# A change to a kernel

A Trainium2 kernel in raw Bass. Each change is traced through the code before it is run; then its result is given, and at the end why.

## The inputs

From the reference program:

~~~python
D_MODEL = 1024
BATCH = 1
SEQ = 1024
DEPTH = 1
SB_HEADS = 8
SB_HEAD_DIM = D_MODEL // SB_HEADS
SB_WIDTH = SB_HEADS * SB_HEAD_DIM
SB_BLOCK = 128
HG_HEADS = 8
HG_KEY_DIM = 128
HG_VAL_DIM = D_MODEL // HG_HEADS
HG_KEY_WIDTH = HG_HEADS * HG_KEY_DIM
HG_VAL_WIDTH = HG_HEADS * HG_VAL_DIM
HG_CHUNK = 64
N_BRANCHES = 2
RMS_EPS = 1e-6
IN_WIDTHS = (SB_WIDTH, SB_WIDTH, SB_WIDTH, SB_WIDTH,
             HG_KEY_WIDTH, HG_KEY_WIDTH, HG_VAL_WIDTH, HG_VAL_WIDTH,
             N_BRANCHES * D_MODEL)
IN_WIDTH = sum(IN_WIDTHS)
kernel_name = "hybrid_stickbreak_hgrn2_gated"
_drawn_inputs = setup_inputs
def setup_inputs(seed: int = 0) -> dict:
    key = jax.random.key(seed)
    ks = jax.random.split(key, 11)
    f32 = jnp.float32
    x = jax.random.normal(ks[0], (BATCH, SEQ, D_MODEL), f32)
    norm_g = 1.0 + 0.02 * jax.random.normal(ks[1], (DEPTH, D_MODEL), f32)
    w_in = jax.random.normal(ks[2], (DEPTH, D_MODEL, IN_WIDTH), f32) * D_MODEL ** -0.5
    b_gate = 0.1 * jax.random.normal(ks[3], (DEPTH, N_BRANCHES * D_MODEL), f32)
    lb_logits = 0.5 * jax.random.normal(ks[4], (DEPTH + 1, HG_HEADS, HG_KEY_DIM), f32)
    hg_norm_g = 1.0 + 0.02 * jax.random.normal(ks[5], (DEPTH, HG_HEADS, HG_VAL_DIM), f32)
    w_sb_proj = jax.random.normal(ks[6], (DEPTH, SB_WIDTH, D_MODEL), f32) * SB_WIDTH ** -0.5
    w_hg_proj = jax.random.normal(ks[7], (DEPTH, HG_VAL_WIDTH, D_MODEL), f32) * HG_VAL_WIDTH ** -0.5
    w_out = jax.random.normal(ks[8], (DEPTH, D_MODEL, D_MODEL), f32) * D_MODEL ** -0.5
    final_norm_g = 1.0 + 0.02 * jax.random.normal(ks[9], (D_MODEL,), f32)
    return {"x": x, "norm_g": norm_g, "w_in": w_in, "b_gate": b_gate, "lb_logits": lb_logits,
            "hg_norm_g": hg_norm_g, "w_sb_proj": w_sb_proj, "w_hg_proj": w_hg_proj,
            "w_out": w_out, "final_norm_g": final_norm_g}
def setup_inputs(seed=0):
    import zlib
    import numpy as np
    out = dict(_drawn_inputs(seed))
    spreads = {}
    factors = {'norm_g': 4.786,
     'b_gate': 4.224,
     'lb_logits': 3.246,
     'hg_norm_g': 8.0,
     'final_norm_g': 2.849}
    for name, (base, spread) in spreads.items():
        noise = np.random.default_rng([zlib.crc32(name.encode()), seed]).standard_normal(out[name].shape)
        drawn = base * np.exp(spread * noise) if base else spread * noise
        out[name] = __import__('jax').numpy.asarray(drawn.astype(out[name].dtype))
    for name, factor in factors.items():
        out[name] = (out[name] * factor).astype(out[name].dtype)
    return out
~~~

## The kernel

This version passes the check below. Parts that the changes do not touch are left out, as marked.

~~~python
from contextlib import ExitStack
import concourse.bass as bass
from concourse import mybir
F32 = mybir.dt.float32
F32R = mybir.dt.float32r
BF16 = mybir.dt.bfloat16
I32 = mybir.dt.int32
ACT = mybir.ActivationFunctionType
ALU = mybir.AluOpType
P = 128
D = 1024
S = 1024
KT = D // P
NT = S // P
HEADS = 8
HALF = S // 2
SLOTS = 16
EPS = 1e-6
SB_SCALE = float(P) ** -0.5
LEVELS = 7
MASKED = 5
IDENT_MADE = 2
CONSTANTS = 9 + 2 * MASKED
SBUF_BASE = 16512
SB_Q, SB_K, SB_V, SB_Z, HG_Q, HG_F, HG_I, HG_Z, GATES = range(9)
HEAD_PANELS = (SB_Q, SB_K, HG_Q, HG_F, SB_Z, HG_Z, SB_V, HG_I)
PANEL_SLOT = (0, 1, 0, 1, 0, 1, 2, 3)
GATE_STEP = HEADS
N_GATE_PANELS = 2 * D // P
N_HEAD_PANELS = HEADS * len(HEAD_PANELS)
SB_PANEL0 = N_HEAD_PANELS + N_GATE_PANELS
HG_PANEL0 = SB_PANEL0 + D // P
OUT_PANEL0 = HG_PANEL0 + D // P
TAIL_SLOT0 = 10 * SLOTS
HEAD_SPLITS = {0: 1, 2: 2, 4: 3, 6: 4, 8: 5, 9: 6, 10: 7, 12: 8}
GATE_SPLITS = {0: 1, 2: 2, 4: 3, 6: 4, 8: 5, 10: 6, 12: 7, 14: 8}
START_ORDER = (0, 2, 1, 3) + tuple(range(4, SLOTS))
OUT_COLUMNS = (0, 2, 3, 1, 4, 5, 6, 7)
QK_SLOT = {0: 0, 1: 1, 2: 2, 3: 3, 5: 4, 7: 5, 9: 6, 11: 7}
TR_SLOT = {1: 0, 2: 1, 3: 2, 4: 3, 7: 4, 9: 5, 11: 6, 13: 7}
PV_SLOT = {2: 0, 3: 1, 4: 2, 5: 3, 8: 4, 10: 5, 12: 6, 14: 7}
def tr_group(j, part):
    return j if j < 4 else 4 + 2 * (j - 4) + part
def need(engine, semaphore, value):
    if isinstance(value, int) and value <= 0:
        return
    engine.wait_ge(semaphore, value)
def build(nc, x, norm_g, w_in, b_gate, lb_logits, hg_norm_g, w_sb, w_hg, w_out, final_g, out):
    ctx = ExitStack()
    with ctx:
        def sem(name):
            return ctx.enter_context(nc.semaphore(name))
        def place(name, offset, free, dt=F32):
            return nc.alloc_sbuf_tensor_at(name, [P] + list(free), dt, offset=SBUF_BASE + offset)
        KB = 1024
        hT_hi = place("hT_hi", 0, [KT, S], F32R)
        hT_lo = place("hT_lo", 32 * KB, [KT, S], F32R)
        ohg_hi = place("ohg_hi", 0, [KT, S], F32R)
        ohg_lo = place("ohg_lo", 32 * KB, [KT, S], F32R)
        wo_hi = place("wo_hi", 0, [4, KT, P], F32R)
        wo_lo = place("wo_lo", 16 * KB, [4, KT, P], F32R)
        x_again = place("x_again", 32 * KB, [NT, D])
        w_raw = place("w_raw", 64 * KB, [2, KT, P])
        w_hi = place("w_hi", 72 * KB, [4, KT, P], F32R)
        w_lo = place("w_lo", 88 * KB, [4, KT, P], F32R)
        WORK = 104 * KB
        SET = 36 * KB
        def in_sets(name, at, free):
            return [place(f"{name}{i}", WORK + i * SET + at * KB, free) for i in range(2)]
        qT = in_sets("qT", 0, [S])
        kT = in_sets("kT", 4, [S])
        vv = in_sets("vv", 8, [NT, 2, P])
        zT = in_sets("zT", 16, [S])
        hzT = in_sets("hzT", 20, [S])
        hq = in_sets("hq", 24, [S])
        hk = in_sets("hk", 28, [S])
        forget = in_sets("forget", 32, [S])
        sq_lo = [place(f"sq_lo{i}", WORK + i * SET + 28 * KB, [S], F32R) for i in range(2)]
        sq_hi = [place(f"sq_hi{i}", WORK + i * SET + 32 * KB, [S], F32R) for i in range(2)]
        at = WORK + 2 * SET
        beta = place("beta", at, [S])
        kappa = place("kappa", at + 4096, [S + 1])
        wT = place("wT", at + 8224, [2, NT, P])
        scT = place("scT", at + 16416, [S])
        sb_parts = place("sb_parts", at + 20512, [2, HALF], F32R)
        hg_parts = place("hg_parts", at + 24608, [2, HALF], F32R)
        at += 28704
        ident = place("ident", at, [P])
        mean_w = place("mean_w", at + 512, [P], F32R)
        level_mask = place("level_mask", at + 1024, [MASKED, P // 2])
# ... lines 91 to 99 left out
        before = place("before", at + 320, [P], BF16)
        not_before = place("not_before", at + 576, [P], BF16)
        x_tok = place("x_tok", WORK, [NT, D])
        square_dump = place("square_dump", WORK + 32 * KB, [D])
        osb_hi = place("osb_hi", WORK, [KT, S], F32R)
        osb_lo = place("osb_lo", WORK + 32 * KB, [KT, S], F32R)
        y_hi = place("y_hi", WORK, [KT, S], F32R)
        y_lo = place("y_lo", WORK + 32 * KB, [KT, S], F32R)
        y_sum = place("y_sum", WORK + 64 * KB, [KT, S])
        res = place("res", WORK + 64 * KB, [NT, D])
        gate_in = place("gate_in", WORK + 96 * KB, [2, HALF])
        fg = place("fg", WORK + 96 * KB, [D])
        last_dump = place("last_dump", 64 * KB, [D])
        gate_out = [place("gate_out0", WORK, [2, HALF]), place("gate_out1", WORK + 64 * KB, [2, HALF])]
        osb_d = nc.dram_tensor("osb_d", (HEADS, P, 2, S), F32, kind="Internal").ap()
        ohg_d = nc.dram_tensor("ohg_d", (HEADS, P, 2, S), F32, kind="Internal").ap()
        gate_d = nc.dram_tensor("gate_d", (N_GATE_PANELS, P, S), F32, kind="Internal").ap()
        banks = ctx.enter_context(nc.psum_tensor("banks", [P, 8, HALF], F32))
        pj = [banks[:, 0, :], banks[:, 1, :]]
        score = banks[:, 2:4, :].rearrange("p a n -> p (a n)")
        turned = banks[:, 4, :]
        attended = banks[:, 5, :]
# ... lines 122 to 136 left out
        w_ready = sem("w_ready")
        proj_done = sem("proj_done")
        proj_sig = sem("proj_sig")
        proj_free = [sem("proj_free0"), sem("proj_free1")]
# ... lines 141 to 148 left out
        wT_ready = sem("wT_ready")
        pv_done = sem("pv_done")
        sb_taken = sem("sb_taken")
        sb_hi = sem("sb_hi")
        sb_split = sem("sb_split")
        sb_stored = sem("sb_stored")
        hs_done = sem("hs_done")
        hs_taken = sem("hs_taken")
# ... lines 157 to 167 left out
        hn_done = sem("hn_done")
        rms_done = sem("rms_done")
        hg_norm = sem("hg_norm")
        hg_hi = sem("hg_hi")
        hg_split = sem("hg_split")
        hg_stored = sem("hg_stored")
        gate_made = sem("gate_made")
        gate_stored = [sem("gate_stored0"), sem("gate_stored1")]
        osb_in = sem("osb_in")
        ohg_in = sem("ohg_in")
        gate_loaded = [sem("gate_loaded0"), sem("gate_loaded1")]
        gated = sem("gated")
        y_part = sem("y_part")
        y_hi_ready = sem("y_hi_ready")
        y_ready = sem("y_ready")
        x_again_in = sem("x_again_in")
        fg_in = sem("fg_in")
        out_done = sem("out_done")
# ... lines 186 to 192 left out
        def halfs(t, b):
            return t[:, b * HALF:(b + 1) * HALF]
# ... lines 195 to 198 left out
        def xT_bank(g):
            return banks[:, g if g < KT else 2 + (g - KT) % 6, :]
        def out_bank(g):
            return banks[:, (g + 2) % 8, :]
# ... lines 203 to 289 left out
            def step(h, splits):
                for u in range(SLOTS):
                    if u in splits:
                        p = splits[u]
                        slot = PANEL_SLOT[p] if splits is not GATE_SPLITS and p < 8 else p % 2
                        split(8 * h + p, p % 2, slot)
# ... lines 296 to 310 left out
        def _(act):
            act.wait_ge(const_made, IDENT_MADE)
            nc.scalar.activation(square_dump[:, 0:P], ident[:, :], ACT.Sqrt).then_inc(ss_done, 1)
            def split(parity, slot, loads_before):
                act.wait_ge(w_loaded[parity], 16 * loads_before + 16)
                nc.scalar.activation(w_hi[:, slot, :, :], w_raw[:, parity, :, :], ACT.Copy).then_inc(w_hi_ready, 1)
# ... lines 317 to 334 left out
            take_hT(0)
            split(1, 1, 0)
            norm_tiles(4, 2)
            def evacuate(h, u, s, position):
                p, b = u // 2, u % 2
                act.wait_ge(proj_done, 16 * h + position + 1)
                if u == 0:
                    need(act, sb_split, 2 * (h - 1))
                group = HEAD_PANELS[p]
                if group in (SB_Q, SB_K):
                    nc.scalar.activation(halfs((qT if group == SB_Q else kT)[s], b), pj[b], ACT.Copy).then_inc(proj_free[b], 1)
                elif group == HG_F:
                    nc.scalar.activation(halfs(forget[s], b), pj[b], ACT.Sigmoid).then_inc(proj_free[b], 1)
                elif group in (SB_V, HG_I):
                    t = 2 * (u - 12)
                    nc.scalar.activation(vv[s][:, t:t + 2, :, :], pj[b].rearrange("p (t g e) -> p t g e", t=2, g=2),
                                         ACT.Copy).then_inc(proj_free[b], 1)
                else:
                    dst = {HG_Q: hq, SB_Z: zT, HG_Z: hzT}[group][s]
                    nc.scalar.activation(halfs(dst, b), pj[b], ACT.Sigmoid).then_inc(proj_sig, 1)
            def make_gate(r, u):
                p, b = u // 2, u % 2
                act.wait_ge(proj_done, 16 * (GATE_STEP + r) + u + 1)
                if r == 0 and u == 0:
                    act.wait_ge(sb_split, 2 * (HEADS - 1))
                need(act, gate_stored[b], 16 * (8 * r + p))
                nc.scalar.activation(gate_out[r][:, b, :], pj[b], ACT.Sigmoid,
                                     bias=bg[:, 8 * r + p:8 * r + p + 1]).then_inc(proj_free[b], 1)
# ... lines 363 to 376 left out
            def attend_hg(a, u, s):
                if u == 8:
                    act.wait_ge(ktr_done, a + 1)
                    for b in range(2):
                        nc.scalar.activation(halfs(forget[s], b), halfs(hb, b), ACT.Copy).then_inc(kt_ready, 1)
                if u == 11:
                    act.wait_ge(ho_done, a + 1)
                    for b in range(2):
                        nc.scalar.activation(halfs(scT, b), halfs(hb, b), ACT.Square).then_inc(sq_done, 1)
                if u == 12:
                    act.wait_ge(hn_done, a + 1)
                    for b in range(2):
                        nc.scalar.activation(halfs(scT, b), halfs(hb, b), ACT.Sqrt, bias=EPS).then_inc(rms_done, 1)
            def store(what, a, b):
                split_sem, stored_sem, parts, dram = {"sb": (sb_split, sb_stored, sb_parts, osb_d),
                                                      "hg": (hg_split, hg_stored, hg_parts, ohg_d)}[what]
                act.wait_ge(split_sem, 2 * a + b + 1)
                act.dma_start(dram[a][:, :, b * HALF:(b + 1) * HALF], parts[:, :, :].bitcast(F32)).then_inc(stored_sem, 16)
            def step(h, attend, s, stores_before=True):
                gates = isinstance(h, int) and h >= GATE_STEP
                splits = GATE_SPLITS if gates else HEAD_SPLITS
                for u in range(SLOTS):
                    if attend and u in TR_SLOT and TR_SLOT[u] >= 4:
                        take_turned(h - 1, TR_SLOT[u], 0)
                    if gates:
                        make_gate(h - GATE_STEP, u)
                    else:
                        evacuate(h, u, s, u)
                    if attend and u in TR_SLOT:
                        take_turned(h - 1, TR_SLOT[u], 1 if TR_SLOT[u] >= 4 else 0)
                    if u in splits:
                        p = splits[u]
                        split(p % 2, PANEL_SLOT[p] if p < 8 and not gates else p % 2, 4 * h + p // 2)
                    if attend and u in QK_SLOT:
                        sigmoids(h - 1, QK_SLOT[u])
                    if u == 0 and stores_before:
                        store("sb", h - 2, 1)
                    if attend:
                        attend_hg(h - 1, u, 1 - s)
                        if u == 7:
                            store("sb", h - 1, 0)
                        if u >= 14:
                            store("hg", h - 1, u - 14)
                    if gates and not attend:
                        come_back(u)
            def come_back(u):
                if u == 2:
                    store("sb", HEADS - 1, 1)
                if u == 5:
                    act.wait_ge(sb_stored, 32 * HEADS)
                    act.wait_ge(hg_split, 2 * HEADS)
                if 5 <= u < 5 + HEADS:
                    for part, dst in enumerate((osb_hi, osb_lo)):
                        act.dma_start(dst[:, u - 5, :].bitcast(F32), osb_d[u - 5][:, part, :]).then_inc(osb_in, 16)
                if u == 13:
                    act.wait_ge(hg_stored, 32 * HEADS)
                    for b in range(2):
                        act.dma_start(gate_in[:, b, :], halfs(gate_d[0], b)).then_inc(gate_loaded[b], 16)
            for position, u in enumerate(START_ORDER):
# ... lines 436 to 456 left out
                for b in range(2 if more else 0):
                    act.wait_ge(gated, 4 * i + (2 * c + b + 1))
                    act.dma_start(gate_in[:, b, :], gate_d[2 * i + (c + 1)][:, b * HALF:(b + 1) * HALF]).then_inc(gate_loaded[b], 16)
            def fetch_ohg(e):
                for part, dst in enumerate((ohg_hi, ohg_lo)):
                    act.dma_start(dst[:, bass.ds(e, 1), :].rearrange("p a n -> p (a n)").bitcast(F32),
                                  ohg_d[e][:, part, :]).then_inc(ohg_in, 16)
            with act.Fori(0, KT // 2) as i:
                for c in range(2):
                    fetch_ohg(2 * i + c)
                    tail_panel(i, c, True)
            with act.Fori(KT // 2, KT - 1) as i:
                tail_panel(i, 0, True)
# ... lines 470 to 484 left out
        def _(dve):
# ... lines 486 to 503 left out
            def evacuate(h, u, s):
                p, b = u // 2, u % 2
                group = HEAD_PANELS[p]
                if group in (HG_Q, SB_Z, HG_Z):
                    dve.wait_ge(proj_sig, 6 * h + {HG_Q: 0, SB_Z: 2, HG_Z: 4}[group] + b + 1)
                    dst = halfs({HG_Q: hq, SB_Z: zT, HG_Z: hzT}[group][s], b)
                    v.tensor_tensor(dst, pj[b], dst, ALU.mult).then_inc(proj_free[b], 1)
                elif group == HG_F:
                    dve.wait_ge(proj_free[b], 8 * h + p + 1)
                    f = halfs(forget[s], b)
                    v.tensor_scalar(f, f, one_m_lb[:, bass.ds(h, 1)], lb[:, bass.ds(h, 1)], ALU.mult, ALU.add).then_inc(forget_ready, 1)
                    dve.wait_ge(forget_ready, 2 * h + b + 1)
                    v.tensor_scalar(halfs(hk[s], b), f, -1.0, 1.0, ALU.mult, ALU.add).then_inc(hk_ready, 1)
            def weigh(a, j):
                n = (j + 1) * P
                dve.wait_ge(sig_done, 8 * a + j + 1)
                v.tensor_tensor(kappa[:, S - P:S], kappa[:, S - P:S], not_before[:, :], ALU.max).then_inc(masked, 1)
                v.tensor_tensor(beta[:, S - P:S], beta[:, S - P:S], before[:, :], ALU.mult).then_inc(masked, 1)
                dve.wait_ge(masked, 16 * a + 2 * j + 2)
                back = kappa[:, S - n:S][:, ::-1]
                v.tensor_tensor_scan(back, back, back, 1.0, ALU.mult, ALU.min).then_inc(scan_done, 1)
                dve.wait_ge(scan_done, 8 * a + j + 1)
                v.tensor_tensor(beta[:, S - n:S], beta[:, S - n:S], kappa[:, S - n + 1:S + 1], ALU.mult).then_inc(w_done, 1)
            def finish_sb(a, b, s):
                dve.wait_ge(pv_done, 8 * a + 4 * b + 4)
                o = halfs(qT[s], b)
                v.tensor_tensor(o, attended, halfs(zT[s], b), ALU.mult).then_inc(sb_taken, 1)
                dve.wait_ge(sb_taken, 2 * a + b + 1)
                need(dve, sb_stored, 32 * a + 16 * b)
                v.tensor_copy(sb_parts[:, 0, :], o).then_inc(sb_hi, 1)
                dve.wait_ge(sb_hi, 2 * a + b + 1)
                v.tensor_tensor(sb_parts[:, 1, :], o, sb_parts[:, 0, :].bitcast(F32), ALU.subtract).then_inc(sb_split, 1)
            def finish_hg(a, b, s):
                o = halfs(hq[s], b)
                need(dve, hg_stored, 32 * a + 16 * b)
                v.tensor_copy(hg_parts[:, 0, :], o).then_inc(hg_hi, 1)
                dve.wait_ge(hg_hi, 2 * a + b + 1)
                v.tensor_tensor(hg_parts[:, 1, :], o, hg_parts[:, 0, :].bitcast(F32), ALU.subtract).then_inc(hg_split, 1)
            def grow(a, m, s):
                size = 1 << (m - 1)
                pairs = S // (2 * size)
# ... lines 545 to 555 left out
            def attend_hg(a, u, s):
                if u == 0:
                    dve.wait_ge(hs_done, 8 * a + 1)
                    v.tensor_tensor(scT[:, :].rearrange("p (n t) -> p n t", n=NT), hb.rearrange("p (n t) -> p n t", n=NT),
                                    ident[:, :].unsqueeze(1).broadcast_to([P, NT, P]), ALU.mult).then_inc(hs_taken, 1)
                    v.tensor_tensor(hq[s][:, :], hq[s][:, :], forget[s][:, :], ALU.mult).then_inc(decayed, 1)
                if 1 <= u <= LEVELS:
                    size = 1 << (u - 1)
                    dve.wait_ge(hs_done, 8 * a + u + 1)
                    dve.wait_ge(decayed, 8 * a + u)
                    even, odd = grow(a, u, s)
                    half = halfs(hb, (u + 1) % 2)
                    chunks = scT[:, :].rearrange("p (n t) -> p n t", n=NT)
                    if size >= 32:
                        for first in range(0, P, 2 * size):
                            last = v.tensor_copy(chunks[first:first + size, :, first + size:first + 2 * size],
                                                 half.rearrange("p (n t) -> p n t", n=NT)[first:first + size, :, first // 2:first // 2 + size])
                        last.then_inc(hs_taken, 1)
                    else:
                        dve.wait_ge(const_made, CONSTANTS)
                        dve.wait_ge(hs_taken, 8 * a + u)
                        v.copy_predicated(chunks[0:P - size].rearrange("p n (i two b) -> p n i two b", two=2, b=size)[:, :, :, 1, :],
                                          level_mask[0:P - size, u - 1, :].bitcast(I32).rearrange("p (i b) -> p i b", b=size)
                                          .unsqueeze(1).broadcast_to([P - size, NT, P // 2 // size, size]),
                                          half[0:P - size].rearrange("p (n i b) -> p n i b", n=NT, b=size)).then_inc(hs_taken, 1)
                    multiply_totals(a, u, even, odd)
                if u == 9:
                    dve.wait_ge(kv_done, a + 1)
                    dve.wait_ge(decayed, 8 * a + 8)
                    for n in range(NT - 1):
                        new, kv = hk[s][:, n * P:(n + 1) * P], hb[:, n * P:(n + 1) * P]
                        if n == 0:
                            v.tensor_copy(new, kv).then_inc(state_step, 1)
                        else:
                            dve.wait_ge(state_step, 7 * a + n)
                            v.scalar_tensor_tensor(out=new, in0=hk[s][:, (n - 1) * P:n * P], scalar=chunk_total[:, n:n + 1],
                                                   in1=kv, op0=ALU.mult, op1=ALU.add).then_inc(state_step, 1)
                if u == 11:
                    for b in range(2):
                        dve.wait_ge(sq_done, 2 * a + b + 1)
                        v.tensor_scalar(halfs(hq[s], b), halfs(hb, b), hgn[:, bass.ds(a, 1)], None, ALU.mult).then_inc(on_done, 1)
                        v.tensor_copy(halfs(sq_hi[s], b), halfs(scT, b)).then_inc(sq_hi_ready, 1)
                        dve.wait_ge(sq_hi_ready, 2 * a + b + 1)
                        v.tensor_tensor(halfs(sq_lo[s], b), halfs(scT, b), halfs(sq_hi[s], b).bitcast(F32), ALU.subtract).then_inc(sq_split, 1)
                if u == 12:
                    dve.wait_ge(rms_done, 2 * a + 2)
                    v.reciprocal(scT[:, :], scT[:, :]).then_inc(hg_norm, 1)
                    dve.wait_ge(hg_norm, 3 * a + 1)
                    dve.wait_ge(on_done, 2 * a + 2)
                    v.tensor_tensor(hq[s][:, :], hq[s][:, :], scT[:, :], ALU.mult).then_inc(hg_norm, 1)
                    dve.wait_ge(hg_norm, 3 * a + 2)
                    v.tensor_tensor(hq[s][:, :], hq[s][:, :], hzT[s][:, :], ALU.mult).then_inc(hg_norm, 1)
                    dve.wait_ge(hg_norm, 3 * a + 3)
                if u in (13, 14):
                    finish_hg(a, u - 13, s)
            def step(h, attend, s):
                for u in range(SLOTS):
                    if not (isinstance(h, int) and h >= GATE_STEP):
                        evacuate(h, u, s)
                    if attend:
                        if u in QK_SLOT:
                            weigh(h - 1, QK_SLOT[u])
                        attend_hg(h - 1, u, 1 - s)
                        if u == 6:
                            finish_sb(h - 1, 0, 1 - s)
                        if u == 15:
                            finish_sb(h - 1, 1, 1 - s)
# ... lines 623 to 627 left out
                step(2 * i + 2, True, 0)
                step(2 * i + 3, True, 1)
            step(GATE_STEP, True, 0)
            for b in range(2):
                dve.wait_ge(gate_stored[b], 16 * N_GATE_PANELS)
            def gate_sb(t, b, load):
                dve.wait_ge(proj_done, 2 * t + (TAIL_SLOT0 + b + 1))
                dve.wait_ge(gate_loaded[b], 16 * t + 16)
                dst = y_sum[:, t, b * HALF:(b + 1) * HALF] if isinstance(t, int) else y_sum[:, bass.ds(t, 1), b * HALF:(b + 1) * HALF].rearrange("p a n -> p (a n)")
                v.tensor_tensor(dst, pj[b], gate_in[:, b, :], ALU.mult).then_inc(gated, 1)
            with dve.Fori(0, KT) as t:
                gate_sb(t, 0, None)
                gate_sb(t, 1, None)
            with dve.Fori(0, KT) as t:
                for b in range(2):
                    dve.wait_ge(proj_done, 2 * t + (TAIL_SLOT0 + 2 * KT + b + 1))
                    dve.wait_ge(gate_loaded[b], 16 * t + (16 * KT + 16))
# ... lines 645 to 671 left out
        def _(pe):
# ... lines 673 to 683 left out
            def feature_major(b, slot, hi, lo, ready_from=None):
                for k in range(KT):
                    if ready_from is not None:
                        pe.wait_ge(hT_ready, ready_from + k + 1)
                    for z, (w, t) in enumerate(((w_hi, hi), (w_hi, lo), (w_lo, hi))):
                        last = mm(pj[b], w[:, slot, k, :], halfs(t[:, k, :], b), start=k == 0 and z == 0, stop=k == KT - 1 and z == 2)
                return last
# ... lines 691 to 706 left out
                    last = feature_major(b, p % 2, hT_hi, hT_lo, ready_from)
                last.then_inc(proj_done, 1)
            def scores(a, j, s):
                if j > 0:
                    pe.wait_ge(sig_done, 8 * a + j)
                n = (j + 1) * P
                for at in range(0, n, HALF):
                    m = min(HALF, n - at)
                    last = mm(score[:, at:at + m], qT[s][:, j * P:(j + 1) * P], kT[s][:, at:at + m], start=True, stop=True)
                last.then_inc(qk_done, 1)
            def turn(a, j, part):
                g = tr_group(j, part)
# ... lines 719 to 731 left out
            def attend_hg(a, u, s):
                def tile(t, n):
                    return t[:, n * P:(n + 1) * P]
                if u == 0:
                    pe.wait_ge(hk_ready, 2 * a + 2)
                    need(pe, rms_done, 2 * a)
                    for n in range(NT):
                        last = mm(tile(hb, n), tile(hk[s], n), tile(hq[s], n), start=True, stop=True)
                    last.then_inc(hs_done, 1)
                if 1 <= u <= LEVELS:
                    size = 1 << (u - 1)
                    pe.wait_ge(decayed, 8 * a + u)
                    pe.wait_ge(hs_taken, 8 * a + max(1, u - 1))
                    half = halfs(hb, (u + 1) % 2)
                    for n in range(NT):
                        if size >= 32:
                            for first in range(0, P, 2 * size):
                                keys = slice(n * P + first, n * P + first + size)
                                queries = slice(keys.stop, keys.stop + size)
                                column = n * 64 + first // 2
                                last = mm(half[first:first + size, column:column + size], hk[s][:, keys], hq[s][:, queries],
                                          start=True, stop=True)
                        else:
                            odd = tile(hq[s], n).rearrange("p (i two b) -> p i two b", two=2, b=size)[:, :, 1, :]
                            last = mm(half[0:P - size, n * 64:(n + 1) * 64].rearrange("p (i b) -> p i b", b=size),
                                      tile(hk[s], n)[:, 0:P - size], odd, start=True, stop=True)
                    last.then_inc(hs_done, 1)
                if u == 8:
                    pe.wait_ge(decayed, 8 * a + 8)
                    pe.wait_ge(hs_taken, 8 * a + 8)
                    for n in range(NT):
                        last = nc.tensor.transpose(tile(hb, n), tile(hk[s], n), ident[:, :])
                    last.then_inc(ktr_done, 1)
                if u == 9:
                    pe.wait_ge(kt_ready, 2 * a + 2)
                    for n in range(NT - 1):
                        last = mm(tile(hb, n), tile(forget[s], n), vv[s][:, n, 1, :], start=True, stop=True)
                    last.then_inc(kv_done, 1)
                if u == 11:
                    pe.wait_ge(state_step, 7 * a + 7)
                    for n in range(NT):
                        last = mm(tile(hb, n), vv[s][:, n, 1, :], tile(scT, n), start=True, stop=n == 0)
                        if n:
                            last = mm(tile(hb, n), tile(hk[s], n - 1), tile(hq[s], n), start=False, stop=True)
                    last.then_inc(ho_done, 1)
                if u == 12:
                    pe.wait_ge(sq_split, 2 * a + 2)
                    for b in range(2):
                        mm(halfs(hb, b), mean_w[:, :], halfs(sq_hi[s], b), start=True, stop=False)
                        last = mm(halfs(hb, b), mean_w[:, :], halfs(sq_lo[s], b), start=False, stop=True)
                    last.then_inc(hn_done, 1)
            def step(h, attend, s):
                gates = isinstance(h, int) and h >= GATE_STEP
                a, o = h - 1, 1 - s
                for u in range(SLOTS):
                    if attend and u in TR_SLOT and TR_SLOT[u] >= 4:
                        turn(a, TR_SLOT[u], 0)
                    project(h, u, gates)
                    if attend:
                        if u in TR_SLOT:
                            turn(a, TR_SLOT[u], 1 if TR_SLOT[u] >= 4 else 0)
                        if u in QK_SLOT:
                            scores(a, QK_SLOT[u], o)
                        if u in PV_SLOT:
                            attend_sb(a, PV_SLOT[u], o)
                        attend_hg(a, u, o)
# ... lines 798 to 813 left out
            def branch_panel(t, c, first, hi, lo):
                pe.wait_ge(w_ready, t + (SB_PANEL0 + first + 1))
                for b in range(2):
                    if not (isinstance(t, int) and t + first == 0):
                        pe.wait_ge(gated, 2 * t + (2 * first + b - 1))
                    else:
                        pe.wait_ge(proj_free[b], TAIL_SLOT0 // 2)
                    feature_major(b, c, hi, lo).then_inc(proj_done, 1)
            pe.wait_ge(osb_in, 16 * 2 * HEADS)
            branch_panel(0, 0, 0, osb_hi, osb_lo)
            branch_panel(1, 1, 0, osb_hi, osb_lo)
            with pe.Fori(0, KT // 2 - 1) as i:
                branch_panel(2 * i + 2, 0, 0, osb_hi, osb_lo)
                branch_panel(2 * i + 3, 1, 0, osb_hi, osb_lo)
            pe.wait_ge(ohg_in, 16 * 2 * HEADS)
            with pe.Fori(0, KT // 2) as i:
                branch_panel(2 * i, 0, KT, ohg_hi, ohg_lo)
                branch_panel(2 * i + 1, 1, KT, ohg_hi, ohg_lo)
            for g in range(2 * NT):
                c, i = g // NT, g % NT
                if i == 0:
                    pe.wait_ge(w_ready, OUT_PANEL0 + 4 * (c + 1))
                need(pe, res_ready, g - 7)
                if g == 0:
                    pe.wait_ge(y_ready, 2 * KT - 2)
                dst = out_bank(g).rearrange("p (g e) -> p g e", g=4)
                for k in range(KT):
                    if k == KT - 1 and g in (0, NT // 2):
                        pe.wait_ge(y_ready, 2 * KT - 1 + g // (NT // 2))
                    hi, lo = (w_hi, w_lo) if c == 0 else (wo_hi, wo_lo)
                    for z, (y, w) in enumerate(((y_hi, hi), (y_lo, hi), (y_hi, lo))):
                        last = mm(dst, y[:, k, i * P:(i + 1) * P], w[:, :, k, :], start=k == 0 and z == 0, stop=k == KT - 1 and z == 2)
                last.then_inc(out_done, 1)
_INS = ("x", "norm_g", "w_in", "b_gate", "lb_logits", "hg_norm_g", "w_sb_proj", "w_hg_proj", "w_out", "final_norm_g")
def kernel(**inputs):
    import numpy as np
# ... lines 850 to 853 left out
    args = [nc.dram_tensor(name, a.shape, mybir.dt.from_np(a.dtype), kind="ExternalInput").ap() for name, a in arrays.items()]
    out = nc.dram_tensor("out", (1, S, D), F32, kind="ExternalOutput").ap()
# ... lines 856 to 859 left out
~~~

## The check

Each version is built for the chip and then run in the instruction-level simulator with its race detector on. The run must end, and the outputs must be finite and agree with the reference within bounds. A version can fail by a data race, a semaphore race, a deadlock, NaN or inf, wrong values, a read of memory that it has not written, or a refusal by the build. The simulator fills memory that was never written with NaN and refuses most reads of bytes that still belong to an earlier tile.

## Change 1, to the kernel above

~~~diff
--- before.py
+++ after.py
@@ -57,6 +57,7 @@
         hT_lo = place("hT_lo", 32 * KB, [KT, S], F32R)
         ohg_hi = place("ohg_hi", 0, [KT, S], F32R)
         ohg_lo = place("ohg_lo", 32 * KB, [KT, S], F32R)
+        ohg_raw = place("ohg_raw", 32 * KB, [KT, S])
         wo_hi = place("wo_hi", 0, [4, KT, P], F32R)
         wo_lo = place("wo_lo", 16 * KB, [4, KT, P], F32R)
         x_again = place("x_again", 32 * KB, [NT, D])
@@ -65,26 +66,27 @@
         w_lo = place("w_lo", 88 * KB, [4, KT, P], F32R)
         WORK = 104 * KB
         SET = 36 * KB
-        def in_sets(name, at, free):
-            return [place(f"{name}{i}", WORK + i * SET + at * KB, free) for i in range(2)]
+        def in_sets(name, at, free, dt=F32):
+            return [place(f"{name}{i}", WORK + i * SET + at * KB, free, dt) for i in range(2)]
         qT = in_sets("qT", 0, [S])
-        kT = in_sets("kT", 4, [S])
+        q_lo = in_sets("q_lo", 0, [S], F32R)
+        k_hi = in_sets("k_hi", 4, [S], F32R)
         vv = in_sets("vv", 8, [NT, 2, P])
         zT = in_sets("zT", 16, [S])
         hzT = in_sets("hzT", 20, [S])
         hq = in_sets("hq", 24, [S])
         hk = in_sets("hk", 28, [S])
         forget = in_sets("forget", 32, [S])
-        sq_lo = [place(f"sq_lo{i}", WORK + i * SET + 28 * KB, [S], F32R) for i in range(2)]
-        sq_hi = [place(f"sq_hi{i}", WORK + i * SET + 32 * KB, [S], F32R) for i in range(2)]
+        sq_lo = in_sets("sq_lo", 28, [S], F32R)
+        sq_hi = in_sets("sq_hi", 32, [S], F32R)
         at = WORK + 2 * SET
         beta = place("beta", at, [S])
         kappa = place("kappa", at + 4096, [S + 1])
         wT = place("wT", at + 8224, [2, NT, P])
         scT = place("scT", at + 16416, [S])
-        sb_parts = place("sb_parts", at + 20512, [2, HALF], F32R)
-        hg_parts = place("hg_parts", at + 24608, [2, HALF], F32R)
-        at += 28704
+        k_lo = [place(f"k_lo{i}", at + 20512 + 4096 * i, [S], F32R) for i in range(2)]
+        q_hi = place("q_hi", at + 28704, [P], F32R)
+        at += 28704 + 512
         ident = place("ident", at, [P])
         mean_w = place("mean_w", at + 512, [P], F32R)
         level_mask = place("level_mask", at + 1024, [MASKED, P // 2])
@@ -103,6 +105,7 @@
         square_dump = place("square_dump", WORK + 32 * KB, [D])
         osb_hi = place("osb_hi", WORK, [KT, S], F32R)
         osb_lo = place("osb_lo", WORK + 32 * KB, [KT, S], F32R)
+        osb_raw = place("osb_raw", WORK + 32 * KB, [KT, S])
         y_hi = place("y_hi", WORK, [KT, S], F32R)
         y_lo = place("y_lo", WORK + 32 * KB, [KT, S], F32R)
         y_sum = place("y_sum", WORK + 64 * KB, [KT, S])
@@ -111,8 +114,8 @@
         fg = place("fg", WORK + 96 * KB, [D])
         last_dump = place("last_dump", 64 * KB, [D])
         gate_out = [place("gate_out0", WORK, [2, HALF]), place("gate_out1", WORK + 64 * KB, [2, HALF])]
-        osb_d = nc.dram_tensor("osb_d", (HEADS, P, 2, S), F32, kind="Internal").ap()
-        ohg_d = nc.dram_tensor("ohg_d", (HEADS, P, 2, S), F32, kind="Internal").ap()
+        osb_d = nc.dram_tensor("osb_d", (HEADS, P, S), F32, kind="Internal").ap()
+        ohg_d = nc.dram_tensor("ohg_d", (HEADS, P, S), F32, kind="Internal").ap()
         gate_d = nc.dram_tensor("gate_d", (N_GATE_PANELS, P, S), F32, kind="Internal").ap()
         banks = ctx.enter_context(nc.psum_tensor("banks", [P, 8, HALF], F32))
         pj = [banks[:, 0, :], banks[:, 1, :]]
@@ -149,8 +152,12 @@
         wT_ready = sem("wT_ready")
         pv_done = sem("pv_done")
         sb_taken = sem("sb_taken")
-        sb_hi = sem("sb_hi")
-        sb_split = sem("sb_split")
+        k_hi_ready = sem("k_hi_ready")
+        q_hi_ready = sem("q_hi_ready")
+        q_split = sem("q_split")
+        o_hi_ready = sem("o_hi_ready")
+        osb_split = sem("osb_split")
+        ohg_split = sem("ohg_split")
         sb_stored = sem("sb_stored")
         hs_done = sem("hs_done")
         hs_taken = sem("hs_taken")
@@ -168,13 +175,11 @@
         hn_done = sem("hn_done")
         rms_done = sem("rms_done")
         hg_norm = sem("hg_norm")
-        hg_hi = sem("hg_hi")
-        hg_split = sem("hg_split")
         hg_stored = sem("hg_stored")
         gate_made = sem("gate_made")
         gate_stored = [sem("gate_stored0"), sem("gate_stored1")]
         osb_in = sem("osb_in")
-        ohg_in = sem("ohg_in")
+        ohg_in = [sem("ohg_in0"), sem("ohg_in1")]
         gate_loaded = [sem("gate_loaded0"), sem("gate_loaded1")]
         gated = sem("gated")
         y_part = sem("y_part")
@@ -335,14 +340,24 @@
             take_hT(0)
             split(1, 1, 0)
             norm_tiles(4, 2)
+            def set_free(h, u):
+                if u == 0:
+                    need(act, sb_taken, 2 * (h - 1))
+                    need(act, sb_stored, 16 * (2 * h - 3))
+                if u == 1:
+                    need(act, sb_stored, 16 * (2 * h - 2))
+                if u == 4:
+                    need(act, hg_stored, 16 * (2 * h - 2))
             def evacuate(h, u, s, position):
                 p, b = u // 2, u % 2
                 act.wait_ge(proj_done, 16 * h + position + 1)
-                if u == 0:
-                    need(act, sb_split, 2 * (h - 1))
+                if u in (0, 1, 4):
+                    set_free(h, u)
                 group = HEAD_PANELS[p]
-                if group in (SB_Q, SB_K):
-                    nc.scalar.activation(halfs((qT if group == SB_Q else kT)[s], b), pj[b], ACT.Copy).then_inc(proj_free[b], 1)
+                if group == SB_Q:
+                    nc.scalar.activation(halfs(qT[s], b), pj[b], ACT.Copy).then_inc(proj_free[b], 1)
+                elif group == SB_K:
+                    nc.scalar.activation(halfs(k_hi[s], b), pj[b], ACT.Copy).then_inc(k_hi_ready, 1)
                 elif group == HG_F:
                     nc.scalar.activation(halfs(forget[s], b), pj[b], ACT.Sigmoid).then_inc(proj_free[b], 1)
                 elif group in (SB_V, HG_I):
@@ -355,8 +370,8 @@
             def make_gate(r, u):
                 p, b = u // 2, u % 2
                 act.wait_ge(proj_done, 16 * (GATE_STEP + r) + u + 1)
-                if r == 0 and u == 0:
-                    act.wait_ge(sb_split, 2 * (HEADS - 1))
+                if r == 0 and u < 2:
+                    set_free(HEADS, u)
                 need(act, gate_stored[b], 16 * (8 * r + p))
                 nc.scalar.activation(gate_out[r][:, b, :], pj[b], ACT.Sigmoid,
                                      bias=bg[:, 8 * r + p:8 * r + p + 1]).then_inc(proj_free[b], 1)
@@ -387,11 +402,12 @@
                     act.wait_ge(hn_done, a + 1)
                     for b in range(2):
                         nc.scalar.activation(halfs(scT, b), halfs(hb, b), ACT.Sqrt, bias=EPS).then_inc(rms_done, 1)
-            def store(what, a, b):
-                split_sem, stored_sem, parts, dram = {"sb": (sb_split, sb_stored, sb_parts, osb_d),
-                                                      "hg": (hg_split, hg_stored, hg_parts, ohg_d)}[what]
-                act.wait_ge(split_sem, 2 * a + b + 1)
-                act.dma_start(dram[a][:, :, b * HALF:(b + 1) * HALF], parts[:, :, :].bitcast(F32)).then_inc(stored_sem, 16)
+            def store_sb(a, b, s):
+                act.wait_ge(sb_taken, 2 * a + b + 1)
+                act.dma_start(halfs(osb_d[a], b), halfs(qT[s], b)).then_inc(sb_stored, 16)
+            def store_hg(a, b, s):
+                act.wait_ge(hg_norm, 3 * a + 3)
+                act.dma_start(halfs(ohg_d[a], b), halfs(hq[s], b)).then_inc(hg_stored, 16)
             def step(h, attend, s, stores_before=True):
                 gates = isinstance(h, int) and h >= GATE_STEP
                 splits = GATE_SPLITS if gates else HEAD_SPLITS
@@ -410,26 +426,25 @@
                     if attend and u in QK_SLOT:
                         sigmoids(h - 1, QK_SLOT[u])
                     if u == 0 and stores_before:
-                        store("sb", h - 2, 1)
+                        store_sb(h - 2, 1, s)
                     if attend:
                         attend_hg(h - 1, u, 1 - s)
                         if u == 7:
-                            store("sb", h - 1, 0)
+                            store_sb(h - 1, 0, 1 - s)
                         if u >= 14:
-                            store("hg", h - 1, u - 14)
+                            store_hg(h - 1, u - 14, 1 - s)
                     if gates and not attend:
                         come_back(u)
             def come_back(u):
                 if u == 2:
-                    store("sb", HEADS - 1, 1)
-                if u == 5:
+                    store_sb(HEADS - 1, 1, 1)
+                if u == 4:
                     act.wait_ge(sb_stored, 32 * HEADS)
-                    act.wait_ge(hg_split, 2 * HEADS)
-                if 5 <= u < 5 + HEADS:
-                    for part, dst in enumerate((osb_hi, osb_lo)):
-                        act.dma_start(dst[:, u - 5, :].bitcast(F32), osb_d[u - 5][:, part, :]).then_inc(osb_in, 16)
+                    act.wait_ge(hg_stored, 32 * HEADS)
+                if 4 <= u < 4 + HEADS // 2:
+                    for e in (2 * u - 8, 2 * u - 7):
+                        act.dma_start(osb_raw[:, e, :], osb_d[e]).then_inc(osb_in, 16)
                 if u == 13:
-                    act.wait_ge(hg_stored, 32 * HEADS)
                     for b in range(2):
                         act.dma_start(gate_in[:, b, :], halfs(gate_d[0], b)).then_inc(gate_loaded[b], 16)
             for position, u in enumerate(START_ORDER):
@@ -457,13 +472,11 @@
                 for b in range(2 if more else 0):
                     act.wait_ge(gated, 4 * i + (2 * c + b + 1))
                     act.dma_start(gate_in[:, b, :], gate_d[2 * i + (c + 1)][:, b * HALF:(b + 1) * HALF]).then_inc(gate_loaded[b], 16)
-            def fetch_ohg(e):
-                for part, dst in enumerate((ohg_hi, ohg_lo)):
-                    act.dma_start(dst[:, bass.ds(e, 1), :].rearrange("p a n -> p (a n)").bitcast(F32),
-                                  ohg_d[e][:, part, :]).then_inc(ohg_in, 16)
+            def fetch_ohg(e, parity):
+                act.dma_start(ohg_raw[:, bass.ds(e, 1), :].rearrange("p a n -> p (a n)"), ohg_d[e]).then_inc(ohg_in[parity], 16)
             with act.Fori(0, KT // 2) as i:
                 for c in range(2):
-                    fetch_ohg(2 * i + c)
+                    fetch_ohg(2 * i + c, c)
                     tail_panel(i, c, True)
             with act.Fori(KT // 2, KT - 1) as i:
                 tail_panel(i, 0, True)
@@ -504,6 +517,9 @@
             def evacuate(h, u, s):
                 p, b = u // 2, u % 2
                 group = HEAD_PANELS[p]
+                if group == SB_K:
+                    dve.wait_ge(k_hi_ready, 2 * h + b + 1)
+                    v.tensor_tensor(halfs(k_lo[s], b), pj[b], halfs(k_hi[s], b).bitcast(F32), ALU.subtract).then_inc(proj_free[b], 1)
                 if group in (HG_Q, SB_Z, HG_Z):
                     dve.wait_ge(proj_sig, 6 * h + {HG_Q: 0, SB_Z: 2, HG_Z: 4}[group] + b + 1)
                     dst = halfs({HG_Q: hq, SB_Z: zT, HG_Z: hzT}[group][s], b)
@@ -514,9 +530,16 @@
                     v.tensor_scalar(f, f, one_m_lb[:, bass.ds(h, 1)], lb[:, bass.ds(h, 1)], ALU.mult, ALU.add).then_inc(forget_ready, 1)
                     dve.wait_ge(forget_ready, 2 * h + b + 1)
                     v.tensor_scalar(halfs(hk[s], b), f, -1.0, 1.0, ALU.mult, ALU.add).then_inc(hk_ready, 1)
-            def weigh(a, j):
+            def split_q(a, j, s):
+                tile = slice(j * P, (j + 1) * P)
+                v.tensor_copy(q_hi[:, :], qT[s][:, tile]).then_inc(q_hi_ready, 1)
+                dve.wait_ge(q_hi_ready, 8 * a + j + 1)
+                v.tensor_tensor(q_lo[s][:, tile], qT[s][:, tile], q_hi[:, :].bitcast(F32), ALU.subtract).then_inc(q_split, 1)
+            def weigh(a, j, s):
                 n = (j + 1) * P
                 dve.wait_ge(sig_done, 8 * a + j + 1)
+                if j + 1 < NT:
+                    split_q(a, j + 1, s)
                 v.tensor_tensor(kappa[:, S - P:S], kappa[:, S - P:S], not_before[:, :], ALU.max).then_inc(masked, 1)
                 v.tensor_tensor(beta[:, S - P:S], beta[:, S - P:S], before[:, :], ALU.mult).then_inc(masked, 1)
                 dve.wait_ge(masked, 16 * a + 2 * j + 2)
@@ -526,19 +549,7 @@
                 v.tensor_tensor(beta[:, S - n:S], beta[:, S - n:S], kappa[:, S - n + 1:S + 1], ALU.mult).then_inc(w_done, 1)
             def finish_sb(a, b, s):
                 dve.wait_ge(pv_done, 8 * a + 4 * b + 4)
-                o = halfs(qT[s], b)
-                v.tensor_tensor(o, attended, halfs(zT[s], b), ALU.mult).then_inc(sb_taken, 1)
-                dve.wait_ge(sb_taken, 2 * a + b + 1)
-                need(dve, sb_stored, 32 * a + 16 * b)
-                v.tensor_copy(sb_parts[:, 0, :], o).then_inc(sb_hi, 1)
-                dve.wait_ge(sb_hi, 2 * a + b + 1)
-                v.tensor_tensor(sb_parts[:, 1, :], o, sb_parts[:, 0, :].bitcast(F32), ALU.subtract).then_inc(sb_split, 1)
-            def finish_hg(a, b, s):
-                o = halfs(hq[s], b)
-                need(dve, hg_stored, 32 * a + 16 * b)
-                v.tensor_copy(hg_parts[:, 0, :], o).then_inc(hg_hi, 1)
-                dve.wait_ge(hg_hi, 2 * a + b + 1)
-                v.tensor_tensor(hg_parts[:, 1, :], o, hg_parts[:, 0, :].bitcast(F32), ALU.subtract).then_inc(hg_split, 1)
+                v.tensor_tensor(halfs(qT[s], b), attended, halfs(zT[s], b), ALU.mult).then_inc(sb_taken, 1)
             def grow(a, m, s):
                 size = 1 << (m - 1)
                 pairs = S // (2 * size)
@@ -605,16 +616,16 @@
                     v.tensor_tensor(hq[s][:, :], hq[s][:, :], scT[:, :], ALU.mult).then_inc(hg_norm, 1)
                     dve.wait_ge(hg_norm, 3 * a + 2)
                     v.tensor_tensor(hq[s][:, :], hq[s][:, :], hzT[s][:, :], ALU.mult).then_inc(hg_norm, 1)
-                    dve.wait_ge(hg_norm, 3 * a + 3)
-                if u in (13, 14):
-                    finish_hg(a, u - 13, s)
             def step(h, attend, s):
+                for b in range(2):
+                    dve.wait_ge(proj_free[b], 8 * (h - 1) + 1)
+                split_q(h - 1, 0, 1 - s)
                 for u in range(SLOTS):
                     if not (isinstance(h, int) and h >= GATE_STEP):
                         evacuate(h, u, s)
                     if attend:
                         if u in QK_SLOT:
-                            weigh(h - 1, QK_SLOT[u])
+                            weigh(h - 1, QK_SLOT[u], 1 - s)
                         attend_hg(h - 1, u, 1 - s)
                         if u == 6:
                             finish_sb(h - 1, 0, 1 - s)
@@ -628,16 +639,30 @@
                 step(2 * i + 2, True, 0)
                 step(2 * i + 3, True, 1)
             step(GATE_STEP, True, 0)
+            def split_branch(raw, hi, lo, done, e, hi_before):
+                def tile(t):
+                    return t[:, bass.ds(e, 1), :].rearrange("p a n -> p (a n)")
+                v.tensor_copy(tile(hi), tile(raw)).then_inc(o_hi_ready, 1)
+                dve.wait_ge(o_hi_ready, e + (hi_before + 1))
+                v.tensor_tensor(tile(lo), tile(raw), tile(hi).bitcast(F32), ALU.subtract).then_inc(done, 1)
+            for b in range(2):
+                dve.wait_ge(gate_stored[b], 16 * N_GATE_PANELS // 2)
+            dve.wait_ge(osb_in, 16 * KT)
+            with dve.Fori(0, KT) as e:
+                split_branch(osb_raw, osb_hi, osb_lo, osb_split, e, 0)
             for b in range(2):
                 dve.wait_ge(gate_stored[b], 16 * N_GATE_PANELS)
-            def gate_sb(t, b, load):
+            def gate_sb(t, b):
                 dve.wait_ge(proj_done, 2 * t + (TAIL_SLOT0 + b + 1))
                 dve.wait_ge(gate_loaded[b], 16 * t + 16)
-                dst = y_sum[:, t, b * HALF:(b + 1) * HALF] if isinstance(t, int) else y_sum[:, bass.ds(t, 1), b * HALF:(b + 1) * HALF].rearrange("p a n -> p (a n)")
+                dst = y_sum[:, bass.ds(t, 1), b * HALF:(b + 1) * HALF].rearrange("p a n -> p (a n)")
                 v.tensor_tensor(dst, pj[b], gate_in[:, b, :], ALU.mult).then_inc(gated, 1)
-            with dve.Fori(0, KT) as t:
-                gate_sb(t, 0, None)
-                gate_sb(t, 1, None)
+            with dve.Fori(0, KT // 2) as i:
+                for c in range(2):
+                    gate_sb(2 * i + c, 0)
+                    gate_sb(2 * i + c, 1)
+                    dve.wait_ge(ohg_in[c], 16 * i + 16)
+                    split_branch(ohg_raw, ohg_hi, ohg_lo, ohg_split, 2 * i + c, KT)
             with dve.Fori(0, KT) as t:
                 for b in range(2):
                     dve.wait_ge(proj_done, 2 * t + (TAIL_SLOT0 + 2 * KT + b + 1))
@@ -707,12 +732,15 @@
                     last = feature_major(b, p % 2, hT_hi, hT_lo, ready_from)
                 last.then_inc(proj_done, 1)
             def scores(a, j, s):
+                pe.wait_ge(q_split, 8 * a + j + 1)
                 if j > 0:
                     pe.wait_ge(sig_done, 8 * a + j)
                 n = (j + 1) * P
+                low = q_lo[s][:, j * P:(j + 1) * P]
                 for at in range(0, n, HALF):
                     m = min(HALF, n - at)
-                    last = mm(score[:, at:at + m], qT[s][:, j * P:(j + 1) * P], kT[s][:, at:at + m], start=True, stop=True)
+                    for z, (q, k) in enumerate(((q_hi[:, :], k_hi), (q_hi[:, :], k_lo), (low, k_hi))):
+                        last = mm(score[:, at:at + m], q, k[s][:, at:at + m], start=z == 0, stop=z == 2)
                 last.then_inc(qk_done, 1)
             def turn(a, j, part):
                 g = tr_group(j, part)
@@ -819,31 +847,38 @@
                     else:
                         pe.wait_ge(proj_free[b], TAIL_SLOT0 // 2)
                     feature_major(b, c, hi, lo).then_inc(proj_done, 1)
-            pe.wait_ge(osb_in, 16 * 2 * HEADS)
+            pe.wait_ge(osb_split, KT)
             branch_panel(0, 0, 0, osb_hi, osb_lo)
             branch_panel(1, 1, 0, osb_hi, osb_lo)
             with pe.Fori(0, KT // 2 - 1) as i:
                 branch_panel(2 * i + 2, 0, 0, osb_hi, osb_lo)
                 branch_panel(2 * i + 3, 1, 0, osb_hi, osb_lo)
-            pe.wait_ge(ohg_in, 16 * 2 * HEADS)
+            pe.wait_ge(ohg_split, KT)
             with pe.Fori(0, KT // 2) as i:
                 branch_panel(2 * i, 0, KT, ohg_hi, ohg_lo)
                 branch_panel(2 * i + 1, 1, KT, ohg_hi, ohg_lo)
-            for g in range(2 * NT):
+            def out_group(g, first, n):
                 c, i = g // NT, g % NT
-                if i == 0:
-                    pe.wait_ge(w_ready, OUT_PANEL0 + 4 * (c + 1))
+                hi, lo = (w_hi, w_lo) if c == 0 else (wo_hi, wo_lo)
+                dst = out_bank(g)[:, first * P:(first + n) * P].rearrange("p (g e) -> p g e", g=n)
+                for k in range(KT):
+                    for z, (y, w) in enumerate(((y_hi, hi), (y_lo, hi), (y_hi, lo))):
+                        last = mm(dst, y[:, k, i * P:(i + 1) * P], w[:, first:first + n, k, :], start=k == 0 and z == 0, stop=k == KT - 1 and z == 2)
+                return last
+            pe.wait_ge(y_ready, 2 * KT - 1)
+            pe.wait_ge(w_ready, OUT_PANEL0 + 3)
+            for g in range(2):
+                out_group(g, 2, 2)
+            pe.wait_ge(w_ready, OUT_PANEL0 + 4)
+            for g in range(2):
+                out_group(g, 0, 2).then_inc(out_done, 1)
+            for g in range(2, 2 * NT):
+                if g == NT // 2:
+                    pe.wait_ge(y_ready, 2 * KT)
+                if g == NT:
+                    pe.wait_ge(w_ready, OUT_PANEL0 + KT)
                 need(pe, res_ready, g - 7)
-                if g == 0:
-                    pe.wait_ge(y_ready, 2 * KT - 2)
-                dst = out_bank(g).rearrange("p (g e) -> p g e", g=4)
-                for k in range(KT):
-                    if k == KT - 1 and g in (0, NT // 2):
-                        pe.wait_ge(y_ready, 2 * KT - 1 + g // (NT // 2))
-                    hi, lo = (w_hi, w_lo) if c == 0 else (wo_hi, wo_lo)
-                    for z, (y, w) in enumerate(((y_hi, hi), (y_lo, hi), (y_hi, lo))):
-                        last = mm(dst, y[:, k, i * P:(i + 1) * P], w[:, :, k, :], start=k == 0 and z == 0, stop=k == KT - 1 and z == 2)
-                last.then_inc(out_done, 1)
+                out_group(g, 0, 4).then_inc(out_done, 1)
 _INS = ("x", "norm_g", "w_in", "b_gate", "lb_logits", "hg_norm_g", "w_sb_proj", "w_hg_proj", "w_out", "final_norm_g")
 def kernel(**inputs):
     import numpy as np
~~~

### Trace

1. Hunks in order.
   - `ohg_raw` aliases `ohg_lo`; `q_lo` aliases `qT`; `k_hi` takes `kT`'s place as F32R.
   - `k_lo[2]` replaces `sb_parts` and `hg_parts`; `q_hi` adds 512 bytes.
   - `osb_raw` aliases `osb_lo`; `osb_d` and `ohg_d` lose their parts dim.
   - Semaphores: four go, and `k_hi_ready`, `q_hi_ready`, `q_split`, `o_hi_ready`, `osb_split`, `ohg_split` and a second `ohg_in` come.
   - ACT: `set_free`, K copied into `k_hi`, gate guard, `store_sb`/`store_hg` straight from `qT`/`hq`, `come_back`, `fetch_ohg` by parity.
   - DVE: `k_lo` subtraction, `split_q`, a shorter `finish_sb`, no `finish_hg`, `split_branch`, regrouped `gate_sb` loop.
   - PE: three-term `scores`, new waits before both branches, `out_group`.

2. Space. The base is 16512 + 106496 + 73728 = 196736. Adding 28704 + 512 gives `ident` at 225952. `ident`, `mean_w` and `level_mask` (5·64·4 = 1280) need 2304, to 228256. Lines 91 to 99 are partly left out. If `at` moves past the mask there, `not_before` ends 832 bytes later, at 229088, against 224 KiB = 229376. That leaves 288 bytes, on that unseen assumption.

3. K evacuation. ACT writes `k_hi` from `pj[b]` and increments `k_hi_ready`. DVE waits for `2 * h + b + 1`, subtracts, and only then raises `proj_free[b]`. ACT and DVE therefore read the bank in turn, and the subtraction has one PSUM input, which is legal. Can `proj_free` now be met by the wrong engine? Its order per bank is 8h+1 (Q, ACT), 8h+2 (K, DVE), 8h+3 (DVE), 8h+4 (ACT). PE refills a bank only once it is freed; `project` is partly left out, so that wait is unseen. The single bank forces the chain.
   Could the later release stall? DVE frees slot u=2 after `weigh(h-1,1)` and `attend_hg` at u=1, both fed by PE slots up to 1. PE needs that release only at u=4. For head 0, `START_ORDER` puts u=2 second and u=4 fifth, and DVE waits only for ACT's copy. No cycle appears in the printed lines.

4. `q_hi` has one buffer. `scores(a,0)` waits for `q_split` 8a+1, raised by `split_q(h-1,0)` at the top of DVE's `step`. `split_q(j+1)` runs after `dve.wait_ge(sig_done, 8 * a + j + 1)`, so the scores that read the old `q_hi` have ended. For j=3, sig_done 8a+4 precedes the overwrite with tile 4, and PE's scores 4 wait for q_split 8a+5. For j=7 there is no further split; the next head's tile 0 comes after DVE has passed sig_done 8a+8. Is `qT` visible to the first split? `proj_free[b] >= 8 * (h - 1) + 1` covers ACT's two Q copies. DVE's calls for heads 0 and 1 lie in lines 623 to 627, left out; the printed calls pass h from 2 up.
   The same-engine dependence from `q_hi` to `q_lo` is covered by the `q_hi_ready` wait. The subtraction overwrites exactly the bytes it reads, with the same pattern. PE's operands are all F32R, each written by ACT or DVE under an F32R name.

5. Score accumulation. Each `at` range lies in one bank: start at z=0, stop at z=2, then the next bank. At j=7 there are two ranges of 512. Only one group is open per bank, which suits the Trainium skill's PSUM page on the bits that a first matmul clears.

6. Does `finish_sb` overwrite `q_lo` while PE reads it? Half 0 is written after pv_done 8a+4, when scores 0 to 3 are already covered by sig_done. Tiles 4 to 7 lie in half 1, written after pv_done 8a+8. Both halves of zT stay until `sb_taken`.

7. Reuse of `qT`/`hq` against the stores.
   - At h=2, u=0: `sb_taken` ≥ 2 and `sb_stored` ≥ 16; only head 0's half 0 has been issued, so 16 is its full count. Half 1 is issued after that slot, and u=1 waits for 32, again the total issued.
   - h=3: 48 then 64.
   - Gates: h=8 needs 16·13 = 208, then 224, before each half of `gate_out0` covers head 6's `qT[0]`.
   - `hq` is rewritten at u=4 after hg_stored 16·(2h−2); at h=2 that is 32, both stores of head 0.
   The Trainium skill's DMA page warns that DMAs sharing a semaphore can fill each other's counts; here each wait equals everything issued so far. `store_hg` waits for 3a+3, which replaces the removed DVE wait. The last multiply's `scT` input needs none: the next multiply already waited for 3a+2.

8. `come_back`. All 16 stores of each branch give 256 = 32·8, waited at u=4. Loads at u=4..7 cover e = 0..7, so `osb_in` reaches 128 = `16 * KT`. `osb_raw` spans WORK+32K..64K: `sq_hi[0]`, then set 1 up to `hq[1]`, all finished by those counts. `osb_hi` covers `gate_out0`; DVE waits for `gate_stored[b]` ≥ 128. Could panel 8's store help fill 128 early? `make_gate` needs `gate_stored[b]` ≥ 16·8 before it makes panel 8, so no ninth store exists yet. `gate_out1` at WORK+64K is outside the written ranges, and the full 256 is still awaited before `y_sum`.
   `gate_in` (at+24576..28672) now covers `k_lo[1]`, last read by scores(7,7); the u=4 wait for all sb stores follows that through pv_done.

9. `split_branch`: `o_hi_ready` reaches e+1 for osb, then e+9 for ohg; 16 copies in order on DVE, so the offset KT is right. PE waits for `osb_split` 8.
   ohg: ACT fetches 2i+c, then `tail_panel` waits for gated up to 4i+2c+2. DVE runs gate_sb(2i+c), then waits for `ohg_in[c]` ≥ 16i+16. Fetch 2 (parity 0) is issued only after gated 4, hence after DVE's wait for fetch 0; no two fetches of one parity overlap. At i=3, c=1, fetch 7 is issued before ACT waits for gated 16, and `ohg_split` becomes 8. `ohg_raw` and `ohg_hi` cover hT, whose readers ended with the gate projections. `tail_panel` is partly left out; its visible waits make no cycle.

10. Output groups. For g=0,1, `out_group(g, 2, 2)` fills columns 256..511 of banks 2 and 3, then `out_group(g, 0, 2)` fills 0..255. The second start clears the bank's bits, not its data, and the first group is closed. `out_done` is raised only by the second part, and g=0..15 give 16 increments. `w_ready` OUT_PANEL0+3 covers columns 0, 2, 3 by `OUT_COLUMNS`, and column 1 is covered by +4. `split_out` and `out_weights` are partly left out, so the panel order on that semaphore is inferred. y_ready 15 covers tokens 0..511 and g=4 waits for 16; g=6,7 then reuse banks 0 and 1. PE's `res_ready` need starts at g=8 as before.

11. Weighing. No fault emerged. The riskiest new access is the single `q_hi`, closed by `dve.wait_ge(sig_done, 8 * a + j + 1)` before each rewrite and `pe.wait_ge(q_split, 8 * a + j + 1)` before each read. What remains open is space in lines 91 to 99 and the unseen order of `w_ready`. The forecast is a pass.

Verdict before the run: it passes the check (chance of passing: 80 in 100).

### Result

The version passed the check.

## Why change 1 passed

A near version failed with a semaphore race:

~~~text
SemaphoreRace: Activation (I-1664) increments semaphore 165:osb_in from 16 to 32 and is not ordered after DVE (I-8399)'s wait for it >= 16, which can be met by Activation (I-1658) (incremented it to 16) and also by this update: on hardware the wait may pass after either.
~~~

From that version to this one (the hunks that bear on the fault; one other is left out):

~~~diff
--- before.py
+++ after.py
@@ -442,6 +442,7 @@
                     act.wait_ge(sb_stored, 32 * HEADS)
                     act.wait_ge(hg_stored, 32 * HEADS)
-                if 4 <= u < 4 + HEADS:
-                    act.dma_start(osb_raw[:, u - 4, :], osb_d[u - 4]).then_inc(osb_in, 16)
+                if 4 <= u < 4 + HEADS // 2:
+                    for e in (2 * u - 8, 2 * u - 7):
+                        act.dma_start(osb_raw[:, e, :], osb_d[e]).then_inc(osb_in, 16)
                 if u == 13:
                     for b in range(2):
@@ -472,9 +473,9 @@
                     act.wait_ge(gated, 4 * i + (2 * c + b + 1))
                     act.dma_start(gate_in[:, b, :], gate_d[2 * i + (c + 1)][:, b * HALF:(b + 1) * HALF]).then_inc(gate_loaded[b], 16)
-            def fetch_ohg(e):
-                act.dma_start(ohg_raw[:, bass.ds(e, 1), :].rearrange("p a n -> p (a n)"), ohg_d[e]).then_inc(ohg_in, 16)
+            def fetch_ohg(e, parity):
+                act.dma_start(ohg_raw[:, bass.ds(e, 1), :].rearrange("p a n -> p (a n)"), ohg_d[e]).then_inc(ohg_in[parity], 16)
             with act.Fori(0, KT // 2) as i:
                 for c in range(2):
-                    fetch_ohg(2 * i + c)
+                    fetch_ohg(2 * i + c, c)
                     tail_panel(i, c, True)
             with act.Fori(KT // 2, KT - 1) as i:
@@ -639,8 +640,7 @@
                 step(2 * i + 3, True, 1)
             step(GATE_STEP, True, 0)
-            def split_branch(raw, hi, lo, loaded, done, e, hi_before):
+            def split_branch(raw, hi, lo, done, e, hi_before):
                 def tile(t):
                     return t[:, bass.ds(e, 1), :].rearrange("p a n -> p (a n)")
-                dve.wait_ge(loaded, 16 * e + 16)
                 v.tensor_copy(tile(hi), tile(raw)).then_inc(o_hi_ready, 1)
                 dve.wait_ge(o_hi_ready, e + (hi_before + 1))
@@ -648,17 +648,20 @@
             for b in range(2):
                 dve.wait_ge(gate_stored[b], 16 * N_GATE_PANELS // 2)
+            dve.wait_ge(osb_in, 16 * KT)
             with dve.Fori(0, KT) as e:
-                split_branch(osb_raw, osb_hi, osb_lo, osb_in, osb_split, e, 0)
+                split_branch(osb_raw, osb_hi, osb_lo, osb_split, e, 0)
             for b in range(2):
                 dve.wait_ge(gate_stored[b], 16 * N_GATE_PANELS)
-            def gate_sb(t, b, load):
+            def gate_sb(t, b):
                 dve.wait_ge(proj_done, 2 * t + (TAIL_SLOT0 + b + 1))
                 dve.wait_ge(gate_loaded[b], 16 * t + 16)
-                dst = y_sum[:, t, b * HALF:(b + 1) * HALF] if isinstance(t, int) else y_sum[:, bass.ds(t, 1), b * HALF:(b + 1) * HALF].rearrange("p a n -> p (a n)")
+                dst = y_sum[:, bass.ds(t, 1), b * HALF:(b + 1) * HALF].rearrange("p a n -> p (a n)")
                 v.tensor_tensor(dst, pj[b], gate_in[:, b, :], ALU.mult).then_inc(gated, 1)
-            with dve.Fori(0, KT) as t:
-                gate_sb(t, 0, None)
-                gate_sb(t, 1, None)
-                split_branch(ohg_raw, ohg_hi, ohg_lo, ohg_in, ohg_split, t, KT)
+            with dve.Fori(0, KT // 2) as i:
+                for c in range(2):
+                    gate_sb(2 * i + c, 0)
+                    gate_sb(2 * i + c, 1)
+                    dve.wait_ge(ohg_in[c], 16 * i + 16)
+                    split_branch(ohg_raw, ohg_hi, ohg_lo, ohg_split, 2 * i + c, KT)
             with dve.Fori(0, KT) as t:
                 for b in range(2):
~~~

The easiest break was reading a branch back from DRAM over a counted semaphore. `come_back` issues all eight `osb_raw` loads on `osb_in` with no DVE wait between them.

In the near version `split_branch` waited with `dve.wait_ge(loaded, 16 * e + 16)`. For the first tile that is 16. The message says I-1658 and I-1664 can both meet that wait, and that nothing orders I-1664 after it. Nor is I-1664 ordered after the increment of I-1658, since ACT issues both with no wait on `osb_in` between them. The Trainium skill's DMA page gives the mechanism: engines finish independently, so a later load's increments can fill an earlier load's count, and the first tile could be split before it has landed.

The passing version waits once, `dve.wait_ge(osb_in, 16 * KT)`, which is 128, the total of all eight loads. No other increment can meet it.

The second branch keeps per-tile waits, so it needs a different guard. `fetch_ohg(2 * i + c, c)` uses one semaphore per parity, and ACT passes gated 4 before it issues fetch 2. DVE raises gated 3 and 4 only after waiting for `ohg_in[0]`, so each wait has one load of its parity in flight.

The store waits follow the same rule: `set_free` asks for exactly what has been issued, for example 208 and then 224 at the first gates.

On a chip. No chip run of this version is shown, and a pass in the simulator leaves that open.

The trace in hindsight. The forecast was right. Steps 8 and 9 decided it: "`osb_in` reaches 128 = `16 * KT`" is the full count, and "no two fetches of one parity overlap" holds by the gated waits. Step 8 did not say why a per-tile wait on `osb_in` would race.

Step 7 is false at "The last multiply's `scT` input": that multiply reads `hq[s]` and `hzT[s]`. `scT` is read by the multiply before it, which DVE waits out with `3 * a + 2`.

The space sum of step 2 guessed at left-out lines; the result settles that the build fits. Step 10's order on `w_ready` and `y_ready`, step 3's PE wait and step 4's first two heads rested on left-out lines; no fault arose there in this run.

To carry over. When several DMAs that raise one semaphore are issued with no wait between them, check that each wait asks for the total issued so far. Where a wait is per transfer, check that the next transfer on that semaphore is ordered after the wait, or after the increments that the wait counts.
